# A change to a kernel

A Trainium2 kernel in Tile. Each change is traced through the code before it is run; then its result is given, and at the end why.

## The inputs

From the reference program:

~~~python
D_MODEL = 1024
BATCH = 1
SEQ = 1024
DEPTH = 2
DN_HEADS = 8
DN_DK = 64
DN_DV = 64
DN_CONV = 5
DN_CHUNK = 64
ATTN_HEADS = 8
ATTN_KV_HEADS = 2
ATTN_GROUP = ATTN_HEADS // ATTN_KV_HEADS
ATTN_HD = 64
WINDOW = 128
ATTN_BLOCK = 128
ATTN_SPAN = ATTN_BLOCK + 2 * WINDOW
D_FF = 4 * D_MODEL
NORM_EPS = 1e-6
DN_QK = DN_HEADS * DN_DK
DN_V = DN_HEADS * DN_DV
DN_CONV_CH = 2 * DN_QK + DN_V
ATTN_Q = ATTN_HEADS * ATTN_HD
ATTN_KV = ATTN_KV_HEADS * ATTN_HD
IN_SPLITS = (DN_QK, DN_QK, DN_V, DN_V, 4 * DN_HEADS, ATTN_Q, ATTN_KV, ATTN_KV, 2 * D_MODEL)
IN_COLS = 2 * DN_QK + 2 * DN_V + 4 * DN_HEADS + ATTN_Q + 2 * ATTN_KV + 2 * D_MODEL
kernel_name = "hybrid_gdn_swa_bidir_encoder"
_first_inputs = setup_inputs
_narrow_inputs = setup_inputs
~~~

The reference program's inputs, by name, type and shape:

~~~text
x: float32 [1, 1024, 1024]
w_in: float32 [2, 1024, 4896]
conv_w: float32 [2, 5, 1536]
a_log: float32 [2, 2, 8]
dt_bias: float32 [2, 2, 8]
dn_norm_w: float32 [2, 64]
attn_sink: float32 [2, 8]
w_up_a: float32 [2, 512, 1024]
w_up_b: float32 [2, 512, 1024]
w_out: float32 [2, 1024, 1024]
norm_mix_pre: float32 [2, 1024]
norm_mix_post: float32 [2, 1024]
norm_mlp_pre: float32 [2, 1024]
norm_mlp_post: float32 [2, 1024]
w_mlp_in: float32 [2, 1024, 4096]
w_mlp_out: float32 [2, 4096, 1024]
~~~

## The kernel

This version passes the check below. Parts that the changes do not touch are left out, as marked.

~~~python
import numpy as np
from contextlib import ExitStack
import concourse.bass as bass
import concourse.tile as tile
from concourse import mybir
from concourse._compat import with_exitstack
F32 = mybir.dt.float32
F32R = mybir.dt.float32r
BF16 = mybir.dt.bfloat16
AF = mybir.ActivationFunctionType
ALU = mybir.AluOpType
AX = mybir.AxisListType.X
PSUM = bass.MemoryType.PSUM
P = 128
S = 1024
D = 1024
NT = S // P
DEPTH = 2
NH = 8
NPAIR = 4
DFF = 4096
EPS = 1e-6
NEG = -1.0e4
MASKED = -1.0e30
PAIR_STEP = 2
PAIR_AT = (-2, 0, 2, 2, 4, 5)
# ... lines 27 to 33 stand in the diff
C_DQ, C_DK, C_DV, C_DZ, C_GT, C_AQ, C_AK, C_AV, C_GA, C_GB = (
    0, 512, 1024, 1536, 2048, 2080, 2592, 2720, 2848, 3872)
def shape_constants():
    m = np.arange(P)[:, None]
    j = np.arange(P)[None, :]
    same = (m // 64) == (j // 64)
    m0, m1 = m < 64, m >= 64
    j0, j1 = j < 64, j >= 64
    one = lambda c: c.astype(np.float32)
    mats = [
        one(same & (m <= j)),
        one(same & (m >= j)),
        one(m <= j),
# ... lines 47 to 54 left out
    tri = np.stack(mats, axis=1)
# ... lines 56 to 59 left out
    ident = np.eye(P, dtype=np.float32)
    return ident, tri.astype(np.float32), bias.astype(np.float32)
@with_exitstack
def trunk(ctx, tc, x, w_in, conv_w, a_log, dt_bias, dn_norm_w, attn_sink, w_up_a, w_up_b, w_out,
# ... lines 64 to 66 left out
    V, A, G, T, SY = nc.vector, nc.scalar, nc.gpsimd, nc.tensor, nc.sync
    pool = lambda name, bufs=1, **k: tc.tile_pool(name=name, bufs=bufs, reuse_waits="tile", **k)
    def tap(name, ap):
        if taps is not None and name in taps:
            SY.dma_start(taps[name], ap)
    cst = ctx.enter_context(tc.tile_pool(name="cst", bufs=1))
# ... lines 73 to 81 left out
    def ps_mm(name, tag=None):
        if tag is None:
            tag = mm_tags[mm_n[0] % len(mm_tags)]
            mm_n[0] += 1
        return psm.tile([P, 512], F32, tag=tag, bufs=1 if tag == "d" else 2, name=name)
    def ps_ax(name, tag=None):
        if tag is None:
            tag = ("a", "b", "a", "b", "c")[ax_n[0] % 5]
            ax_n[0] += 1
        return psx.tile([P, 512], F32, tag=tag, bufs=1 if tag == "c" else 2, name=name)
    ident = cst.tile([P, P], F32, name="ident")
    SY.dma_start(ident, c_ident)
    mhalf = cst.tile([P, 16], F32, name="mhalf")
    V.memset(mhalf, -0.5)
    cw = cst.tile([P, 12, 2 * 5], F32, name="cw")
    nsink = cst.tile([P, 2, NH], F32, name="nsink")
    dnw = cst.tile([P, 2, 64], F32, name="dnw")
    dtb = cst.tile([P, 2, 16], F32, name="dtb")
    rate = cst.tile([P, 2, 16], F32, name="rate")
    def params():
        SY.dma_start(nsink, attn_sink.partition_broadcast(P))
        SY.dma_start(dnw, dn_norm_w.partition_broadcast(P))
        SY.dma_start(dtb, dt_bias.rearrange("l d h -> l (d h)").partition_broadcast(P))
        SY.dma_start(rate, a_log.rearrange("l d h -> l (d h)").partition_broadcast(P))
# ... lines 106 to 111 stand in the diff
            V.tensor_tensor(dst_lo, src, dst_hi, ALU.subtract)
        else:
            A.activation(dst_hi, src, AF.Copy, scale=scale)
            V.scalar_tensor_tensor(dst_lo, src, scale, dst_hi, ALU.mult, ALU.subtract)
    def weight_unit(wp, src, kk, n, name, tag="whl", scale=None):
        st = wp.tile([P, 1024], F32, tag="st", bufs=3, name="st_" + name)
        SY.dma_start(st[:, :kk * n].rearrange("p (k n) -> p k n", n=n), src)
        w = wp.tile([P, 2, 1024], F32R, tag=tag, bufs=5, name="w_" + name)
        split(w[:, 0, :kk * n], w[:, 1, :kk * n], st[:, :kk * n], scale)
# ... lines 121 to 135 stand in the diff
        ss = pl.tile([P, 1], F32, tag="nss", bufs=2, name="nss")
        A.activation(xn, xt, AF.Square, accum_out=ss)
        r = rstd_of(pl, ss, 1, 1.0 / D, "n")
        V.scalar_tensor_tensor(xn, xt, r[:, 0:1], wrow, ALU.mult, ALU.mult)
        dst = halves[t // 4]
        c0 = (t % 4) * P
        for q in range(2):
            ps = ps_ax("ps_nT")
            for k in range(4):
                T.transpose(ps[:, k * P:(k + 1) * P], xn[:, (4 * q + k) * P:(4 * q + k + 1) * P], ident)
            pv = ps.rearrange("p (k n) -> p k n", n=P)
            split(dst[:, 0, 4 * q:4 * q + 4, c0:c0 + P], dst[:, 1, 4 * q:4 * q + 4, c0:c0 + P], pv)
    def wrow_tile(pl, src, name):
        w = pl.tile([P, D], F32, tag="wrow", bufs=2, name=name)
        SY.dma_start(w, src.partition_broadcast(P))
# ... lines 151 to 153 left out
    for l in range(depth):
        last_layer = l == depth - 1
        dr = lambda shape, name, dt=F32: tc.dram_tile(shape, dt, name=f"{name}_{l}")
        Zd = dr([S, 512], "Zd")
        TMd = [dr([NPAIR, NT, P, P], f"TM{j}") for j in range(2)]
        GR = [dr([2, NT, NH, P], f"GR{k}") for k in range(2)]
        LKd = [dr([NT, P, NPAIR, 512], f"LK{d}") for d in range(2)]
        XDd = [[dr([64, 32, 32], f"XD{p}{d}") for d in range(2)] for p in range(NPAIR)]
        YDd = [[dr([64, 32, 32], f"YD{p}{d}") for d in range(2)] for p in range(NPAIR)]
        Yd = [dr([NPAIR, NT, P, P], f"Y{d}") for d in range(2)]
        Vvd = dr([NPAIR, NT, P, P], "Vv")
        OBd = [[dr([4, P, 2 * P], f"OB{kv}{hf}") for hf in range(2)] for kv in range(2)]
        TGd = [[dr([P, S], f"TG{g}{c}") for c in range(8)] for g in range(2)]
        MBd = [dr([P, S], f"MB{c}") for c in range(8)]
# ... lines 168 to 170 left out
        with pool(f"W12_{l}") as wp:
            wp_bufs = dict(tag="whl")
            dec = wp.tile([P, 2, NPAIR, NT], F32, name="dec")
            def traced_unit(loads, width, name):
                st = wp.tile([P, 1024], F32, tag="st", bufs=2, name="st_" + name)
                for o, n, src in loads:
                    SY.dma_start(st[:, :width].rearrange("p (k n) -> p k n", n=n[0])[:, :, o:o + n[1]], src)
                w = wp.tile([P, 2, 1024], F32R, tag="whl", bufs=3, name="w_" + name)
# ... lines 179 to 219 left out
            with pool(f"P1_{l}") as p1, ExitStack() as outer, ExitStack() as inner:
# ... lines 221 to 227 left out
                KDt = p1.tile([P, 2, NPAIR, NT, 2], F32, name="KDt")
# ... lines 229 to 272 left out
                for t, ps in formB("zB"):
                    z_out(ps, 176, 336, t)
                    A.copy(gsb[:, t, :], ps[:, 176:208])
                    pv = ps[:, 208:336].rearrange("p (a d) -> p a d", d=64)
                    split(Vs[:, t, :, 0, :], Vs[:, t, :, 1, :], pv)
                def key_unit():
                    hi, lo = win_unit("ak")
                    for hf in range(2):
                        ps = formA(hi, lo, hf, "ps_ak")
                        cs = slice(512 * hf, 512 * hf + 512)
# ... lines 283 to 302 left out
                if l == 0:
# ... lines 304 to 309 left out
                    V.tensor_scalar(cw, pc[:, :120].rearrange("p (c k) -> p c k", k=10), 0.5, None, ALU.mult)
# ... lines 311 to 314 left out
                dsd = pa.tile([P, 1024], F32, tag="c4", bufs=C4_BUFS, name="dsd")
                tri = [tri_a[:, m] for m in range(8)] + [dsc[:, 0:P], dsc[:, P:2 * P]]
                y, ab, sp = (dsc[:, 256 * i:256 * (i + 1)].rearrange("p (t c) -> p t c", c=32) for i in (1, 2, 3))
                Gt = dsd[:, 0:128].rearrange("p (d t h) -> p d t h", d=2, t=NT)
                LBt = dsd[:, 128:256].rearrange("p (d t h) -> p d t h", d=2, t=NT)
                GLt = dsd[:, 256:512]
                GRt = dsd[:, 512:768]
                V.tensor_tensor(y[:, :, 0:16], gsb[:, :, 0:16],
                                dtb[:, l].unsqueeze(1).to_broadcast([P, NT, 16]), ALU.add)
                V.tensor_scalar(y[:, :, 16:32], gsb[:, :, 16:32], -1.0, None, ALU.mult)
                V.scalar_tensor_tensor(ab, y, -1.0, y, ALU.mult, ALU.max)
                A.activation(ab, ab, AF.Exp, scale=-1.0)
                A.activation(ab, ab, AF.Ln, bias=1.0)
                V.scalar_tensor_tensor(sp, y, 0.0, ab, ALU.max, ALU.add)
                for d in range(2):
                    V.tensor_tensor(Gt[:, d], sp[:, :, 8 * d:8 * d + 8],
                                    rate[:, l, 8 * d:8 * d + 8].unsqueeze(1).to_broadcast([P, NT, 8]), ALU.mult)
                    V.tensor_scalar(LBt[:, d], sp[:, :, 16 + 8 * d:24 + 8 * d], -1.0, None, ALU.mult)
                V.tensor_scalar(Gt, Gt, -1.0, None, ALU.mult)
                pg = ps_ax("ps_g")
                for kind in range(2):
                    for d in range(2):
                        T.matmul(pg[:, (2 * kind + d) * 64:(2 * kind + d + 1) * 64], lhsT=tri[2 * kind + d],
                                 rhs=Gt[:, d].rearrange("p t h -> p (t h)"), start=True, stop=True)
                A.copy(GLt, pg[:, :256])
                pr = ps_ax("ps_gr")
                for kind in range(2):
                    T.transpose(pr[:, kind * P:(kind + 1) * P], GLt[:, kind * P:(kind + 1) * P], ident)
                A.copy(GRt, pr[:, :256])
                for kind in range(2):
                    SY.dma_start(GR[kind].rearrange("d t h i -> (d t h) i"), GRt[:, kind * P:(kind + 1) * P])
                pcs = ps_ax("ps_c")
                for d in range(2):
                    gv = Gt[:, d].rearrange("p t h -> p (t h)")
                    lb = LBt[:, d].rearrange("p t (r h) -> p t r h", h=2)
                    for m in range(3):
                        sl = slice((3 * d + m) * 64, (3 * d + m + 1) * 64)
                        lhs = tri[4 + 2 * d + m] if m < 2 else tri[8 + d]
                        T.matmul(pcs[:, sl], lhsT=lhs, rhs=gv, start=True, stop=True)
                        src = pcs[:, sl].rearrange("p (t r h) -> p t r h", t=NT, h=2)
# ... lines 355 to 360 stand in the diff
                        ps = formA(hi, lo, hf, "ps_gt")
                        tg_ = p1.tile([P, 512], F32, tag="ev", bufs=2, name="tg")
                        A.activation(tg_, ps, AF.Tanh, scale=0.5)
                        SY.dma_start(TGd[g][c][:, 512 * hf:512 * hf + 512], tg_)
                        yield
                def conv_tile(c, name):
                    hi, lo = win_unit(name)
                    pad = pa.tile([P, S + 4], F32, tag="pad", bufs=2, name="pad")
                    G.memset(pad[:, 0:2], 0.0)
                    G.memset(pad[:, S + 2:S + 4], 0.0)
                    for hf in range(2):
                        ps = formA(hi, lo, hf, "ps_cv")
                        A.copy(pad[:, 2 + 512 * hf:2 + 512 * (hf + 1)], ps)
                    cv = pa.tile([P, S], F32, tag="c4", bufs=C4_BUFS, name="cv")
                    wv = cw[:, c, 5 * l:5 * l + 5]
                    A.activation(cv, pad[:, 0:S], AF.Copy, scale=wv[:, 0:1])
                    for j in range(1, 5):
                        V.scalar_tensor_tensor(cv, pad[:, j:j + S], wv[:, j:j + 1], cv, ALU.mult, ALU.add)
                    th = pa.tile([P, S], F32, tag="c4", bufs=C4_BUFS, name="th")
                    A.activation(th, cv, AF.Tanh)
                    V.scalar_tensor_tensor(th, th, 1.0, cv, ALU.add, ALU.mult)
# ... lines 382 to 386 left out
                def attn_scores(kv, qb):
                    s0, s1 = max(0, qb - 1), min(NT, qb + 2)
                    w = (s1 - s0) * P
                    b0 = (s0 - qb + 1) * P
                    qs_ = slice(qb * P, qb * P + P)
                    ks_ = slice(s0 * P, s1 * P)
# ... lines 393 to 396 left out
                    for g in range(4):
                        ps = ps_ax("ps_s", "a")
                        T.matmul(ps[:, :w], lhsT=Qk[:, g, qs_], rhs=Kk[kv][:, 0, ks_], start=True, stop=False)
                        T.matmul(ps[:, :w], lhsT=Qk[:, g, qs_], rhs=Kk[kv][:, 1, ks_], start=False, stop=True)
                        sc = pa.tile([P, 3 * P], F32, tag="sc", bufs=SC_BUFS, name="sc")
                        V.tensor_tensor_reduce(out=sc[:, :w], in0=ps[:, :w], in1=biasb[:, b0:b0 + w],
                                               op0=ALU.add, op1=ALU.max, scale=0.125 * 2.0 ** -(4 * kv + g + 1), scalar=-3.0e38,
# ... lines 404 to 418 left out
                def attn_out(kv, qb, scs):
# ... lines 420 to 422 left out
                    pv = ps_ax("ps_pv", "c")
# ... lines 424 to 444 left out
                def attention(kv):
                    prev = None
                    for qb in range(NT):
                        scs = None
                        for r_ in attn_scores(kv, qb):
                            scs = r_
                            yield
                        if prev is not None:
                            yield from attn_out(*prev)
                        prev = (kv, qb, scs)
                    yield from attn_out(*prev)
                def conv_unit(nm):
                    j, p = "qkv".index(nm[1]), int(nm[2])
                    th = conv_tile(4 * j + p, nm)
                    tm = pa.tile([P, NT, P], F32, tag="c4", bufs=C4_BUFS, name="tm")
                    for q in range(2):
                        ps = ps_mm("ps_tm", "d")
                        for k in range(4):
                            T.transpose(ps[:, k * P:(k + 1) * P], th[:, (4 * q + k) * P:(4 * q + k + 1) * P], ident)
                        tq = tm[:, 4 * q:4 * q + 4, :]
                        A.copy(tq, ps.rearrange("p (t c) -> p t c", c=P))
                        if j == 2:
                            continue
                        sq = pa.tile([P, 512], F32, tag="sq", bufs=1, name="sq")
                        A.activation(sq, ps, AF.Square)
                        ss = pa.tile([P, 8], F32, tag="l2s", bufs=2, name="l2s")
                        V.tensor_reduce(ss, sq.rearrange("p (g d) -> p g d", d=64), op=ALU.add, axis=AX)
                        r = rstd_of(pa, ss, 8, 1.0, "l2")
                        if j == 0:
                            V.tensor_scalar(r, r, 0.125, None, ALU.mult)
                        tq = tq.rearrange("p t (h d) -> p (t h) d", d=64)
                        V.tensor_tensor(tq, tq, r.unsqueeze(2).to_broadcast([P, 8, 64]), ALU.mult)
                    SY.dma_start((TMd[j][p] if j < 2 else Vvd[p]).rearrange("t p c -> p t c"), tm)
                def dense(units):
                    for nm, _ in units:
                        if nm[0] == "a":
                            yield from query_unit(int(nm[2]))
                        else:
                            conv_unit(nm)
                            yield
                mm_tags[:] = ["m"]
                drain(dense(queries[:2]))
                weave(attention(0), dense(convs[:6]), each=(ATT_EACH, 1))
                drain(dense(queries[2:]))
                weave(attention(1), dense(convs[6:]), each=(ATT_EACH, 1))
# ... lines 490 to 496 stand in the diff
                def pair_load(p):
                    for j in (1, 0):
                        tms[p, j] = p1b.tile([P, NT, P], F32, tag="tm", bufs=TM_BUFS, name="tm")
                        SY.dma_start(tms[p, j], TMd[j][p].rearrange("t p c -> p t c"))
                pair_load(0)
                la_slots = [ct[:, 0:1024], ct[:, 1024:2048]]
                la_n = [0]
                Xt = ct[:, 2048:3072].rearrange("p (j i) -> p j i", i=32)
                Lraw = p1b.tile([P, 32, 32], F32, name="Lraw")
                Lxs = [ct[:, 3072:4096].rearrange("p (j i) -> p j i", i=32), p1b.tile([P, 32, 32], F32, name="Lx1")]
                Xis = [ct[:, 4096:5120].rearrange("p (i c) -> p i c", c=32), p1b.tile([P, 32, 32], F32, name="Xi1")]
                tmpx = ct[:, 5120:5376]
                Yts = [ct[:, 5376:6400].rearrange("p (a i) -> p a i", i=64),
# ... lines 510 to 514 left out
                def pair_prep(p):
                    KQ = KQs[p]
                    for q in range(2):
                        for j, tm in enumerate((tms[p, 1], tms[p, 0])):
                            ps = ps_ax("ps_kq")
                            for k in range(4):
                                T.transpose(ps[:, k * P:(k + 1) * P], tm[:, 4 * q + k, :], ident)
                            A.copy(KQ[:, 4 * q:4 * q + 4, j, :], ps.rearrange("p (t c) -> p t c", c=P))
                    for tg in range(4):
                        ts_ = slice(2 * tg, 2 * tg + 2)
                        es = []
                        for d in range(2):
                            g2 = p1b.tile([P, 4, P], F32, tag="gcb", bufs=4, name="g2")
                            SY.dma_start(g2, GR[0][d, ts_, 2 * p:2 * p + 2, :].partition_broadcast(P))
                            for ih in range(2):
                                gv = g2[:, :, 64 * ih:64 * ih + 64]
                                cv_ = Ct[:, d, ih, p, ts_].rearrange("p t h -> p (t h)")
                                G.tensor_tensor(gv, gv, cv_.unsqueeze(2).to_broadcast([P, 4, 64]), ALU.add)
                            sg = 1 if d == 0 else -1
                            G.affine_select(out=g2, in_=g2, pattern=[[0, 4], [sg, P]], compare_op=ALU.is_ge,
                                            fill=NEG, base=0, channel_multiplier=-sg)
                            A.activation(g2, g2, AF.Exp)
                            es.append(g2)
                        las = []
                        for d in range(2):
                            las.append(la_slots[la_n[0] % 2].rearrange("p (t h a i) -> p t h a i", t=2, h=2, a=2))
                            la_n[0] += 1
                        for h in range(2):
                            hs = slice(64 * h, 64 * h + 64)
# ... lines 544 to 555 left out
                def pair_gather(p):
                    Lx, Xi = Lxs[p % 2], Xis[p % 2]
                    for d in range(2):
                        for b in range(4):
                            src = LKd[d][:, 32 * b:32 * b + 32, p, :].rearrange(
# ... lines 561 to 597 left out
                def pair_merge(p):
                    for d in range(2):
                        Yt, Xs, O32, Psb = Yts[d], Xss[d], O32s[d], Psbs[d]
                        pp_ = ps_ax("ps_P")
                        py_ = ps_ax("ps_Y")
                        ppv = pp_.rearrange("p (a i) -> p a i", i=32)
                        pyv = py_.rearrange("p (a i) -> p a i", i=32)
                        for c in range(2):
                            bx, by = 2 * c + d, 2 * c + 1 - d
                            rx, ry = slice(32 * bx, 32 * bx + 32), slice(32 * by, 32 * by + 32)
                            for a in range(16):
                                T.matmul(ppv[ry, a, :], lhsT=O32[rx, a, :], rhs=Xs[rx, a, :], start=True, stop=True)
                            A.activation(Psb[ry], ppv[ry], AF.Copy, scale=-1.0)
                        for c in range(2):
                            bx, by = 2 * c + d, 2 * c + 1 - d
                            rx, ry = slice(32 * bx, 32 * bx + 32), slice(32 * by, 32 * by + 32)
                            cy = 32 * (by % 2)
                            for a in range(16):
                                T.matmul(pyv[rx, a, :], lhsT=Psb[ry, a, :], rhs=Yt[ry, a, cy:cy + 32],
                                         start=True, stop=True)
                            V.tensor_copy(Yt[rx, :, cy:cy + 32], pyv[rx])
                        for h in range(2):
                            SY.dma_start(Yd[d][p, :, :, 64 * h:64 * h + 64].rearrange("t p i -> p t i"),
                                         Yt[:, 8 * h:8 * h + 8, :])
                todo = []
                for p in range(NPAIR):
                    for fn, at in zip((pair_load, pair_prep, pair_gather, pair_inverse, pair_fetch, pair_merge), PAIR_AT):
                        if (fn, p) != (pair_load, 0):
                            todo.append((PAIR_STEP * p + at, p, fn))
                todo.sort(key=lambda e: e[:2])
                for i, (nm, _) in enumerate(gates[:-2]):
                    while todo and todo[0][0] <= i:
                        _, p, fn = todo.pop(0)
                        fn(p)
                    drain(gate_unit(int(nm[1]), int(nm[2])))
                for hf in range(2):
                    for nm, _ in gates[-2:]:
                        drain(gate_unit(int(nm[1]), int(nm[2]), (hf,)))
                for _, p, fn in todo:
                    fn(p)
                inner.close()
                p2 = inner.enter_context(pool(f"P2_{l}"))
# ... lines 640 to 796 stand in the diff
                mT = [act_tile(1, "mT0"), act_tile(2, "mT1")]
                for c2_ in range(4):
                    w_ = up_unit(f"ua{c2_}")
                    for cc in range(2):
                        c = 2 * c2_ + cc
                        for hf in range(2):
                            ps = up_mm(w_, cc, oaT, hf, "ps_ua")
                            ta = p3.tile([P, 512], F32, tag="ta", bufs=6, name="ta")
                            SY.dma_start(ta, TGd[0][c][:, 512 * hf:512 * hf + 512])
                            mb = p3.tile([P, 512], F32, tag="mb", bufs=6, name="mb")
                            SY.dma_start(mb, MBd[c][:, 512 * hf:512 * hf + 512])
                            V.scalar_tensor_tensor(ta, ta, 1.0, ps, ALU.add, ALU.mult)
                            G.tensor_tensor(ta, ta, mb, ALU.add)
                            split(mT[hf][:, 0, c, :], mT[hf][:, 1, c, :], ta, 0.5)
        with pool(f"W45_{l}") as wp:
            h2T = [None, None]
            with pool(f"P4_{l}") as p4:
# ... lines 814 to 816 left out
                for hf in range(2):
                    h2T[hf] = act_tile(hf, f"h2T{hf}")
                    mos = [p4.tile([P, D], F32, tag="mo", bufs=5, name="mo") for _ in range(4)]
                    sss = [p4.tile([P, 2], F32, tag="mss", bufs=6, name="mss") for _ in range(4)]
                    for ch in range(2):
                        units = [weight_unit(wp, wo[:, 2 * u:2 * u + 2, 512 * ch:512 * ch + 512], 2, 512, f"wo{u}")
                                 for u in range(4)]
                        for tq in range(4):
                            t = 4 * hf + tq
                            ps = ps_mm("ps_wo")
                            for k in range(8):
                                uh, ul = units[k // 2]
                                mm3(ps, mT[hf][:, 0, k, tq * P:(tq + 1) * P], mT[hf][:, 1, k, tq * P:(tq + 1) * P],
# ... lines 830 to 833 left out
                            A.activation(jk, ps, AF.Square, accum_out=sss[tq][:, ch:ch + 1])
                            if ch == 1:
                                finish_rows(tc, nc, p4, t, mos[tq], sss[tq], wpost, wpre, x_src, X1d, h2T,
                                            rstd_of, norm_to_T)
            with pool(f"P5_{l}") as p5:
                acc = block(2, [P, NT, D], F32, "acc")
                w1v = w_mlp_in[l].rearrange("(k p) f -> p k f", p=P)
                NG = DFF // 256
                def mlp_in(fs):
                    us, ws = [], []
                    for f in fs:
                        ws.append(weight_unit(wp, w1v[:, :, f * P:(f + 1) * P], 8, P, f"w1_{f}"))
                        us.append(p5.tile([P, 2, S], F32R, tag="u", bufs=4, name="u"))
# ... lines 847 to 862 left out
                def mlp_out(g, us):
# ... lines 864 to 868 left out
                    for t in range(NT):
                        for ch in range(2):
                            cs = slice(512 * ch, 512 * ch + 512)
# ... lines 872 to 885 left out
                def mlp_finish(t):
# ... lines 887 to 890 left out
                    ss = p5.tile([P, 1], F32, tag="fss", bufs=2, name="fss")
# ... lines 892 to 902 left out
                first = mlp_in(range(4))
# ... lines 904 to 909 left out
def drain(g):
    for _ in g:
        pass
def weave(*gens, each):
    gens = [[g, n] for g, n in zip(gens, each)]
    while gens:
        for e in list(gens):
            for _ in range(e[1]):
                if next(e[0], StopIteration) is StopIteration:
                    gens.remove(e)
                    break
def finish_rows(tc, nc, pl, t, mo, ss2, wpost, wpre, x_src, x_dst, halves, rstd_of, norm_to_T):
    V, SY = nc.vector, nc.sync
    xt = pl.tile([P, D], F32, tag="xt", bufs=2, name="xt4")
    SY.dma_start(xt, x_src[t * P:(t + 1) * P, :])
    ss = pl.tile([P, 1], F32, tag="ms1", bufs=2, name="ms1")
# ... lines 926 to 934 left out
def kernel(**inputs):
# ... lines 936 to 942 left out
    def add(name, a):
        arrays[f"in_{name}_dram"] = a
        args.append(nc.dram_tensor(f"in_{name}_dram", a.shape, _mybir.dt.from_np(a.dtype), kind="ExternalInput").ap())
# ... lines 946 to 949 left out
    for i, (shape, dtype) in enumerate(_OUTS):
        dt = _mybir.dt.from_np(_np.dtype(dtype))
        args.append(nc.dram_tensor(f"out_{i}_dram", shape, dt, kind="ExternalOutput").ap())
# ... lines 953 to 957 left out
~~~

## The check

Each version is built for the chip and then run in the instruction-level simulator with its race detector on. The run must end, and the outputs must be finite and agree with the reference within bounds. A version can fail by a data race, a semaphore race, a deadlock, NaN or inf, wrong values, a read of memory that it has not written, or a refusal by the build. The simulator fills memory that was never written with NaN and refuses most reads of bytes that still belong to an earlier tile. Tile gives a tile its slot at its first write; tiles of one tag take their slots in the order in which the code first writes them, while other ready work may be reordered; a deadlock over slots is found when the kernel is built.

## Change 1, to the kernel above

~~~diff
--- before.py
+++ after.py
@@ -27,7 +27,10 @@
 TM_BUFS = 2
 KQ_BUFS = 2
 ATT_EACH = 6
-UP_EACH = 12
+FILL = (8, 0, 0, 1, 3, 2, 1)
+TB_BUFS = 3
+T2_BUFS = 3
+VN_BUFS = 2
 PT_BUFS = 2
 C4_BUFS = 5
 SC_BUFS = 8
@@ -106,6 +109,13 @@
         V.tensor_scalar(nsink, nsink, -1.0, None, ALU.mult)
         V.tensor_scalar(dnw, dnw, 0.5, None, ALU.mult)
         A.activation(rate, rate, AF.Exp)
+    class InOrder:
+        def __init__(self, eng):
+            self.eng = eng
+        def __getattr__(self, op):
+            f = getattr(self.eng, op)
+            return lambda *a, **k: tc.keep_in_program_order(f(*a, **k))
+    Vo, Ao, Go, To, SYo = (InOrder(e) for e in (V, A, G, T, SY))
     def split(dst_hi, dst_lo, src, scale=None):
         if scale is None:
             A.copy(dst_hi, src)
@@ -121,15 +131,15 @@
         hi = w[:, 0, :kk * n].rearrange("p (k n) -> p k n", n=n)
         lo = w[:, 1, :kk * n].rearrange("p (k n) -> p k n", n=n)
         return hi, lo
-    def mm3(o, lh, ll, rh, rl, first, last):
-        T.matmul(o, lhsT=lh, rhs=rh, start=first, stop=False)
-        T.matmul(o, lhsT=lh, rhs=rl, start=False, stop=False)
-        T.matmul(o, lhsT=ll, rhs=rh, start=False, stop=last)
-    def rstd_of(pl, ss, n, inv, tagp, post=None):
+    def mm3(o, lh, ll, rh, rl, first, last, eng=T):
+        eng.matmul(o, lhsT=lh, rhs=rh, start=first, stop=False)
+        eng.matmul(o, lhsT=lh, rhs=rl, start=False, stop=False)
+        eng.matmul(o, lhsT=ll, rhs=rh, start=False, stop=last)
+    def rstd_of(pl, ss, n, inv, tagp, engines=(V, G)):
         ms = pl.tile([P, n], F32, tag=tagp + "ms", bufs=2, name=tagp + "ms")
-        V.tensor_scalar(ms, ss, inv, EPS, ALU.mult, ALU.add)
+        engines[0].tensor_scalar(ms, ss, inv, EPS, ALU.mult, ALU.add)
         r = pl.tile([P, n], F32, tag=tagp + "rs", bufs=2, name=tagp + "rs")
-        G.tensor_tensor(r, ms, mhalf[:, :n], ALU.pow)
+        engines[1].tensor_tensor(r, ms, mhalf[:, :n], ALU.pow)
         return r
     def norm_to_T(pl, xt, wrow, halves, t, tag, tagb):
         xn = pl.tile([P, D], F32, tag=tag, bufs=tagb, name="xn")
@@ -355,6 +365,13 @@
                         dst = (Ct[:, d, m] if m < 2 else KDt[:, d]).rearrange("p r t h -> p t r h")
                         V.tensor_tensor(dst, src, lb, ALU.add)
                 A.activation(KDt, KDt, AF.Exp)
+                pd = ps_ax("ps_dec")
+                for m in (2, 8):
+                    T.matmul(pd[:, 0:P], lhsT=tri[m], rhs=dsd[:, 0:P], start=(m == 2), stop=(m == 8))
+                for h in range(2):
+                    src = pd[64 * h:64 * h + 64, 0:P].rearrange("p (d t r h) -> p d t r h", d=2, t=NT, h=2)[..., h]
+                    for d in range(2):
+                        A.activation(dec[64 * h:64 * h + 64, d].rearrange("p r t -> p t r"), src[:, d], AF.Exp)
                 def gate_unit(g, c, halves=(0, 1)):
                     hi, lo = win_unit(f"g{g}{c}")
                     for hf in halves:
@@ -490,7 +507,8 @@
                 mm_tags[:] = ["m", "m", "d"]
                 inner.close()
                 pk = outer.enter_context(pool(f"PK_{l}"))
-                KQs = [pk.tile([P, NT, 2, P], F32, name=f"KQ{p}") for p in range(NPAIR)]
+                KQall = pk.tile([P, NPAIR, NT, 2, P], F32, name="KQ")
+                KQs = [KQall[:, p] for p in range(NPAIR)]
                 p1b = inner.enter_context(pool(f"P1b_{l}"))
                 ct = block(2, [P, 8192], F32, f"ct_{l}")
                 tms = {}
@@ -640,157 +658,223 @@
                 obT = block(0, [P, 2, 4, S], F32R, "obT")
                 cb = block(1, [P, 8192], F32, f"cb_{l}")
                 ca = block(2, [P, 8192], F32, f"ca_{l}")
-                slots = [cb[:, 0:4096], cb[:, 4096:8192], ca[:, 0:4096]]
-                oacc = ca[:, 4096:8192].rearrange("p (t c) -> p t c", c=512)
+                slots = [c[:, 0:6144] for c in (ca, cb)]
+                oaccs = [c[:, 6144:8192].rearrange("p (t c) -> p t c", c=512) for c in (ca, cb)]
                 for hf in range(2):
                     for kv in range(2):
                         for q in range(2):
-                            ob = p2.tile([P, 512], F32, tag="t2", bufs=3, name="ob")
+                            ob = p2.tile([P, 512], F32, tag="tb", bufs=TB_BUFS, name="ob")
                             SY.dma_start(ob.rearrange("p (b c) -> p b c", b=2),
                                          OBd[kv][hf][2 * q:2 * q + 2].rearrange("b p c -> p b c"))
                             c0 = 512 * hf + 256 * q
                             dst = [obT[:, h, 2 * kv:2 * kv + 2, c0:c0 + 256].rearrange("p a (b i) -> p b a i", i=P)
                                    for h in range(2)]
                             split(dst[0], dst[1], ob.rearrange("p (b a i) -> p b a i", b=2, a=2))
-                Sbd = [p2.tile([P, 2, NPAIR, P], F32, name=f"Sbd{i}") for i in range(2)]
-                for i in range(2):
-                    G.memset(Sbd[i], 0.0)
+                St = p2.tile([P, 2, NPAIR, 64], F32, name="St")
+                G.memset(St, 0.0)
+                hss = [slice(0, 64), slice(64, 128)]
+                heads = [(p, h) for p in range(NPAIR) for h in range(2)]
+                oacc = lambda t: oaccs[t // 4][:, t % 4, :]
+                rows = lambda x: x.rearrange("r p c -> p r c")
+                tile_of = lambda step, d: step if d == 0 else NT - 1 - step
+                seen, kqes = set(), {}
                 def finish_o(t):
-                    o = oacc[:, t, :]
+                    o = oacc(t)
                     ov = o.rearrange("p (h c) -> p h c", c=64)
-                    zs = p2.tile([P, 512], F32, tag="t2", bufs=3, name="zs")
-                    SY.dma_start(zs, Zd[t * P:(t + 1) * P, :])
-                    sq = p2.tile([P, 512], F32, tag="t2", bufs=3, name="osq")
-                    A.activation(sq, o, AF.Square)
+                    zs = p2.tile([P, 512], F32, tag="t2", bufs=T2_BUFS, name="zs")
+                    SYo.dma_start(zs, Zd[t * P:(t + 1) * P, :])
+                    yield
+                    sq = p2.tile([P, 512], F32, tag="t2", bufs=T2_BUFS, name="osq")
+                    Ao.activation(sq, o, AF.Square)
                     ss = p2.tile([P, NH], F32, tag="oss", bufs=2, name="oss")
-                    V.tensor_reduce(ss, sq.rearrange("p (h c) -> p h c", c=64), op=ALU.add, axis=AX)
-                    r = rstd_of(p2, ss, NH, 1.0 / 64, "o")
-                    V.tensor_tensor(ov, ov, r.unsqueeze(2).to_broadcast([P, NH, 64]), ALU.mult)
-                    V.tensor_tensor(o, o, zs, ALU.mult)
-                seen = set()
-                def load_step(n):
-                    step, d = n // 2, n % 2
-                    t = step if d == 0 else NT - 1 - step
-                    sl_ = slots[n % 3]
-                    rows = lambda x: x.rearrange("r p c -> p r c")
-                    o, views = 0, {}
-                    eg = p2.tile([P, NPAIR, P], F32, tag="eg", bufs=2, name="eg")
-                    for h in range(2):
-                        SY.dma_start(eg[64 * h:64 * h + 64], GR[1][d, t].rearrange("(r h) i -> h r i", h=2)[h].partition_broadcast(64))
-                    for nm, w_, src in (("kb", 384, None), ("v", 128, rows(Vvd[:, t])),
-                                        ("y", 128, rows(Yd[d][:, t]))):
-                        views[nm] = sl_[:, o:o + 4 * w_].rearrange("p (r c) -> p r c", c=w_)
-                        o += 4 * w_
-                        if src is not None:
-                            SY.dma_start(views[nm], src)
-                    A.activation(eg, eg, AF.Exp)
-                    V.tensor_copy(dec[:, d, :, t], eg[:, :, P - 1 if d == 0 else 0])
-                    kb = views["kb"]
-                    for p in range(NPAIR):
-                        G.tensor_tensor(kb[:, p, 0:256].rearrange("p (a i) -> p a i", a=2), KQs[p][:, t],
-                                        eg[:, p].unsqueeze(1).to_broadcast([P, 2, P]), ALU.mult)
-                    kd = kb[:, :, 256:384]
-                    SY.dma_start(kd, TMd[1][:, t].rearrange("r p c -> p r c"))
-                    kd = kd.rearrange("p r (h c) -> p r h c", h=2)
-                    G.tensor_tensor(kd, kd, KDt[:, d, :, t].unsqueeze(3).to_broadcast([P, NPAIR, 2, 64]), ALU.mult)
+                    Vo.tensor_reduce(ss, sq.rearrange("p (h c) -> p h c", c=64), op=ALU.add, axis=AX)
+                    r = rstd_of(p2, ss, NH, 1.0 / 64, "o", (Vo, Go))
+                    Go.tensor_tensor(o, o, zs, ALU.mult)
+                    yield
+                    Vo.tensor_tensor(ov, ov, r.unsqueeze(2).to_broadcast([P, NH, 64]), ALU.mult)
+                def blocks(step):
+                    b = slots[step % 2].rearrange("p (d x) -> p d x", d=2)
+                    part = lambda o, n, c: b[:, :, o:o + n].rearrange("p d (r c) -> p d r c", c=c)
+                    return part(0, 512, P), part(512, 512, P), part(1024, 512, P), part(1536, 512, 64), part(2048, 1024, P)
+                def load_step(step, d):
+                    t = tile_of(step, d)
+                    v, y, kd, l10, at = (x[:, d] for x in blocks(step))
                     lk = LKd[d][t].rearrange("p r (h a i) -> p (r h) a i", h=2, a=2)
                     lc = 64 - 64 * d
-                    views["l"] = sl_[:, o:o + 512].rearrange("p (r i) -> p r i", i=64)
-                    SY.dma_start(views["l"], lk[:, :, 0, lc:lc + 64])
-                    o += 512
-                    views["a"] = sl_[:, o:o + 1024].rearrange("p (r i) -> p r i", i=P)
-                    SY.dma_start(views["a"], lk[:, :, 1, :])
-                    return views
-                loaded = {}
-                def scan_step(n):
-                    for m in range(n, min(n + 2, 2 * NT)):
-                        if m not in loaded:
-                            loaded[m] = load_step(m)
-                    step, d = n // 2, n % 2
-                    t = step if d == 0 else NT - 1 - step
-                    vw = loaded.pop(n)
-                    kb, vv, yv, l10, at = vw["kb"], vw["v"], vw["y"], vw["l"], vw["a"]
-                    sb, sn = Sbd[step % 2][:, d], Sbd[(step + 1) % 2][:, d]
-                    f, s = (slice(0, 64), slice(64, 128)) if d == 0 else (slice(64, 128), slice(0, 64))
-                    hss = [slice(0, 64), slice(64, 128)]
-                    pr = ps_ax("ps_scR")
-                    pv = ps_ax("ps_scV")
-                    R = pr.rearrange("p (r c) -> p r c", c=P)
-                    Vp = pv.rearrange("p (r c) -> p r c", c=P)
-                    SU = pv[:, 0:256].rearrange("p (r c) -> p r c", c=64)
-                    rs = p2.tile([P, NPAIR, P], F32, tag="rs", bufs=2, name="rs")
-                    vn = p2.tile([P, NPAIR, P], F32, tag="vn", bufs=2, name="vn")
+                    eg = p2.tile([P, NPAIR, P], F32, tag="eg", bufs=2, name="eg")
+                    SYo.dma_start(v, rows(Vvd[:, t]))
+                    for h in range(2):
+                        SYo.dma_start(eg[64 * h:64 * h + 64],
+                                      GR[1][d, t].rearrange("(r h) i -> h r i", h=2)[h].partition_broadcast(64))
+                    SYo.dma_start(y, rows(Yd[d][:, t]))
+                    SYo.dma_start(l10, lk[:, :, 0, lc:lc + 64])
+                    SYo.dma_start(kd, TMd[1][:, t].rearrange("r p c -> p r c"))
+                    SYo.dma_start(at, lk[:, :, 1, :])
+                    kqes[step, d] = eg
+                def prep_step(step, d):
+                    t, eg = tile_of(step, d), kqes[step, d]
+                    kqe = p2.tile([P, NPAIR, 2, P], F32, tag="kqe", bufs=2, name="kqe")
+                    Ao.activation(eg, eg, AF.Exp)
+                    Go.tensor_tensor(kqe, KQall[:, :, t], eg.unsqueeze(2).to_broadcast([P, NPAIR, 2, P]), ALU.mult)
+                    kd = blocks(step)[2][:, d].rearrange("p r (h c) -> p r h c", h=2)
+                    Go.tensor_tensor(kd, kd, KDt[:, d, :, t].unsqueeze(3).to_broadcast([P, NPAIR, 2, 64]), ALU.mult)
+                    kqes[step, d] = kqe
+                def scan_step(step):
                     last = step == NT - 1
-                    for p in range(NPAIR):
-                        T.matmul(R[:, p], lhsT=kb[:, p, 0:128], rhs=sb[:, p], start=True, stop=True)
+                    sb = sn = St
+                    ts_ = [tile_of(step, d) for d in range(2)]
+                    kqe = [kqes.pop((step, d)) for d in range(2)]
+                    vv, yv, kd, l10, at = blocks(step)
+                    halves = [(hss[0], hss[1]), (hss[1], hss[0])]
+                    R, VP, O = [], [], []
+                    for h in range(2):
+                        R.append(ps_ax("ps_scR", "a").rearrange("p (d r c) -> p d r c", d=2, c=64))
+                        VP.append(ps_ax("ps_scV", "b"))
+                    Vp = [x.rearrange("p (h r c) -> p h r c", h=2, c=64) for x in VP]
+                    SU = [x[:, 0:256].rearrange("p (r c) -> p r c", c=64) for x in VP]
+                    rs = p2.tile([P, 2, 2, NPAIR, 64], F32, tag="rs", bufs=1, name="rs")
+                    vn = p2.tile([P, 2, 2, NPAIR, 64], F32, tag="vn", bufs=VN_BUFS, name="vn")
+                    if step > 0:
+                        for d in range(2):
+                            for p, h in heads:
+                                To.matmul(R[h][:, d, p], lhsT=kqe[d][hss[h], p, 0, :], rhs=sb[hss[h], d, p],
+                                          start=True, stop=True)
+                        for h in range(2):
+                            Vo.tensor_tensor(rs[:, h], vv[:, :, :, hss[h]], R[h], ALU.subtract)
+                    else:
+                        for h in range(2):
+                            Vo.tensor_copy(rs[:, h], vv[:, :, :, hss[h]])
+                    yield
+                    for p, h in heads:
+                        for d, (f, s) in enumerate(halves):
+                            To.matmul(Vp[d][f, h, p], lhsT=yv[f, d, p, hss[h]], rhs=rs[f, h, d, p], start=True, stop=True)
+                    for d, (f, s) in enumerate(halves):
+                        Ao.copy(vn[f, :, d], Vp[d][f])
+                    yield
+                    O.append(ps_ax("ps_scO", "c").rearrange("p (d r c) -> p d r c", d=2, c=64))
+                    O.append(ps_mm("ps_scO", "d").rearrange("p (d r c) -> p d r c", d=2, c=64))
+                    if step > 0:
+                        for d in range(2):
+                            for p, h in heads:
+                                To.matmul(O[h][:, d, p], lhsT=kqe[d][hss[h], p, 1, :], rhs=sb[hss[h], d, p],
+                                          start=((d, p) == (0, 0)), stop=False)
                     if not last:
-                        V.tensor_tensor(sn, sb, dec[:, d, :, t].unsqueeze(2).to_broadcast([P, NPAIR, P]), ALU.mult)
-                    V.tensor_tensor(rs, vv, R, ALU.subtract)
+                        for d in range(2):
+                            Go.tensor_tensor(sn[:, d], sb[:, d],
+                                             dec[:, d, :, ts_[d]].unsqueeze(2).to_broadcast([P, NPAIR, 64]), ALU.mult)
                     yield
-                    for part, first in ((f, True), (s, False)):
-                        if not first:
-                            for p in range(NPAIR):
-                                for h, hs in enumerate(hss):
-                                    T.matmul(R[s, p, hs], lhsT=l10[f, 2 * p + h, :], rhs=vn[f, p, hs],
-                                             start=True, stop=True)
-                            V.tensor_tensor(rs[s], rs[s], R[s], ALU.subtract)
-                            yield
-                        for p in range(NPAIR):
-                            for h, hs in enumerate(hss):
-                                T.matmul(Vp[part, p, hs], lhsT=yv[part, p, hs], rhs=rs[part, p, hs],
-                                         start=True, stop=True)
-                        A.copy(vn[part], Vp[part])
-                        yield
+                    for p, h in heads:
+                        for d, (f, s) in enumerate(halves):
+                            To.matmul(Vp[d][s, h, p], lhsT=l10[f, d, 2 * p + h, :], rhs=vn[f, h, d, p], start=True, stop=True)
+                    for d, (f, s) in enumerate(halves):
+                        Vo.tensor_tensor(rs[s, :, d], rs[s, :, d], Vp[d][s], ALU.subtract)
+                    yield
+                    for p, h in heads:
+                        for d, (f, s) in enumerate(halves):
+                            To.matmul(Vp[d][s, h, p], lhsT=yv[s, d, p, hss[h]], rhs=rs[s, h, d, p], start=True, stop=True)
+                    for d, (f, s) in enumerate(halves):
+                        Ao.copy(vn[s, :, d], Vp[d][s])
+                    yield
                     if not last:
-                        for p in range(NPAIR):
-                            for h, hs in enumerate(hss):
-                                T.matmul(SU[hs, p], lhsT=kb[:, p, 256 + 64 * h:320 + 64 * h], rhs=vn[:, p, hs],
-                                         start=True, stop=True)
-                        for h, hs in enumerate(hss):
-                            V.tensor_tensor(sn[hs, :, hs], sn[hs, :, hs], SU[hs], ALU.add)
-                    for p in range(NPAIR):
-                        T.matmul(R[:, p], lhsT=kb[:, p, 128:256], rhs=sb[:, p], start=True, stop=False)
-                        for h, hs in enumerate(hss):
-                            T.matmul(R[:, p, hs], lhsT=at[:, 2 * p + h, :], rhs=vn[:, p, hs], start=False,
-                                     stop=(h == 1))
-                    od = oacc[:, t, :]
-                    if t in seen:
-                        V.tensor_tensor(od, pr, od, ALU.add)
-                        finish_o(t)
-                    else:
-                        A.copy(od, pr)
-                    seen.add(t)
+                        for d in range(2):
+                            for p, h in heads:
+                                To.matmul(SU[d][hss[h], p], lhsT=kd[:, d, p, hss[h]], rhs=vn[:, h, d, p],
+                                          start=True, stop=True)
+                            Vo.tensor_tensor(sn[:, d], sn[:, d], SU[d], ALU.add)
                     yield
-                def scan():
-                    for n in range(2 * NT):
-                        yield from scan_step(n)
+                    for d in range(2):
+                        for p, h in heads:
+                            To.matmul(O[h][:, d, p], lhsT=at[:, d, 2 * p + h, :], rhs=vn[:, h, d, p],
+                                      start=(step == 0 and (d, p) == (0, 0)), stop=((d, p) == (1, NPAIR - 1)))
+                    for d, t in enumerate(ts_):
+                        od = oacc(t).rearrange("p (r h c) -> p h r c", h=2, c=64)
+                        for h in range(2):
+                            if t in seen:
+                                Vo.tensor_tensor(od[:, h], O[h][:, d], od[:, h], ALU.add)
+                            else:
+                                Ao.copy(od[:, h], O[h][:, d])
+                        seen.add(t)
                 def up_unit(name):
                     return unit(name).rearrange("p a (k n) -> p a k n", n=256)
-                def up_mm(w_, cc, src, hf, name):
-                    ps = ps_mm(name)
+                def up_steps(w_, cc, src, hf, name, eng=T):
+                    ps = ps_mm(name, "m")
+                    cs, hs = slice(cc * P, (cc + 1) * P), slice(512 * hf, 512 * hf + 512)
                     for k in range(4):
-                        cs = slice(cc * P, (cc + 1) * P)
-                        hs = slice(512 * hf, 512 * hf + 512)
-                        mm3(ps, w_[:, 0, k, cs], w_[:, 1, k, cs], src[:, 0, k, hs], src[:, 1, k, hs], k == 0, k == 3)
+                        mm3(ps, w_[:, 0, k, cs], w_[:, 1, k, cs], src[:, 0, k, hs], src[:, 1, k, hs], k == 0, k == 3, eng)
+                        yield ps
+                def up_mm(*a):
+                    *_, ps = up_steps(*a)
                     return ps
                 def upb():
-                    for c2_ in range(4):
-                        w_ = up_unit(f"ub{c2_}")
-                        for cc in range(2):
-                            c = 2 * c2_ + cc
-                            for hf in range(2):
-                                ps = up_mm(w_, cc, obT, hf, "ps_ub")
-                                tb = p2.tile([P, 512], F32, tag="t2", bufs=3, name="tb")
-                                SY.dma_start(tb, TGd[1][c][:, 512 * hf:512 * hf + 512])
-                                V.scalar_tensor_tensor(tb, tb, 1.0, ps, ALU.add, ALU.mult)
-                                SY.dma_start(MBd[c][:, 512 * hf:512 * hf + 512], tb)
+                    tbs = []
+                    def gate_load():
+                        i = len(tbs)
+                        if i < 16:
+                            tbs.append(p2.tile([P, 512], F32, tag="tb", bufs=TB_BUFS, name="tb"))
+                            SYo.dma_start(tbs[i], TGd[1][i // 2][:, 512 * (i % 2):512 * (i % 2) + 512])
+                    for _ in range(TB_BUFS - 1):
+                        gate_load()
+                    for i in range(16):
+                        c, hf = i // 2, i % 2
+                        w_ = up_unit(f"ub{c // 2}")
+                        for n, ps in enumerate(up_steps(w_, c % 2, obT, hf, "ps_ub", To)):
+                            if n < 3:
                                 yield
-                weave(scan(), upb(), each=(UP_EACH, 1))
+                        tb = tbs[i]
+                        Vo.scalar_tensor_tensor(tb, tb, 1.0, ps, ALU.add, ALU.mult)
+                        SYo.dma_start(MBd[c][:, 512 * hf:512 * hf + 512], tb)
+                        gate_load()
+                        yield
+                filler = upb()
+                def fill(n):
+                    for _ in range(n):
+                        next(filler, None)
+                for step in range(2):
+                    for d in range(2):
+                        load_step(step, d)
+                        if step == 0:
+                            prep_step(step, d)
+                fill(FILL[0])
+                prev, fin = None, []
+                for step in range(NT):
+                    cur = scan_step(step)
+                    next(cur)
+                    if prev is not None:
+                        drain(prev)
+                        if step + 1 < NT:
+                            load_step(step + 1, 0), load_step(step + 1, 1)
+                        if step - 1 >= NT // 2:
+                            fin = [finish_o(tile_of(step - 1, e)) for e in range(2)]
+                            for g in fin:
+                                next(g)
+                    fill(FILL[1])
+                    next(cur), fill(FILL[2])
+                    next(cur), fill(FILL[3])
+                    if step + 1 < NT:
+                        prep_step(step + 1, 0), prep_step(step + 1, 1)
+                    next(cur)
+                    for g in fin:
+                        next(g)
+                    fill(FILL[4])
+                    next(cur), fill(FILL[5])
+                    next(cur)
+                    for g in fin:
+                        drain(g)
+                    fin = []
+                    fill(FILL[6])
+                    prev = cur
+                drain(prev)
+                fin = [finish_o(tile_of(NT - 1, e)) for e in range(2)]
+                for g in fin:
+                    next(g)
+                drain(filler)
+                for g in fin:
+                    drain(g)
                 oaT = block(0, [P, 2, 4, S], F32R, "oaT")
                 for t in (3, 4, 2, 5, 1, 6, 0, 7):
                     ps = ps_ax("ps_oT")
                     for k in range(4):
-                        T.transpose(ps[:, k * P:(k + 1) * P], oacc[:, t, k * P:(k + 1) * P], ident)
+                        T.transpose(ps[:, k * P:(k + 1) * P], oacc(t)[:, k * P:(k + 1) * P], ident)
                     split(oaT[:, 0, :, t * P:(t + 1) * P], oaT[:, 1, :, t * P:(t + 1) * P],
                           ps.rearrange("p (k i) -> p k i", i=P))
             with pool(f"P3_{l}", side="right") as p3:
~~~

### Trace

1. Hunks in order.
 - Constants: `UP_EACH` goes; `FILL`, `TB_BUFS=3`, `T2_BUFS=3` and `VN_BUFS=2` arrive.
 - `InOrder` wraps five engines.
 - `mm3` gains `eng`; `rstd_of` gains `engines` and loses `post`.
 - `dec` is now built from two matmuls into a `ps_ax` bank.
 - Four KQ tiles become views of `KQall`.
 - Scan: new slot layout, one state tile `St`, both directions per step, new PSUM tags, and fills of `upb`.

2. Helpers. The old `rstd_of` body never read `post`, and the printed calls pass five arguments. `V`, `G` and `T` exist before the defaults are evaluated. `tc.keep_in_program_order` has no printed definition, so its existence and return value cannot be shown.

3. Does `dec` keep its value?
 - Before, it was exp of `GR[1]` at column 127 (d=0) or 0 (d=1). With `tri[2]` (m<=j) and its mirror, both are the sum over all 128 rows.
 - Now `tri[2]` and `tri[8]` accumulate over `dsd[:, 0:P]`, which is `Gt` in (d t h) order.
 - The content of `tri[8]` is left out. Its use for `KDt`, d=0, is the decay from j to the tile end, hence m>j; the two sum to ones.
 - Rows 64h take head h of pair r, matching the old `"(r h) i -> h r i"`. `src[:, d]` is (t, r), as is the rearranged `dec`.
 - The start matmul covers all 128 columns and the second accumulates on them. The values agree.

4. The extra `ps_ax` call shifts the rotation a,b,a,b,c by one. `pair_merge` holds two consecutive tiles; c never follows c, so no tag needs two of one buffer.

5. `KQall` is 4·8·2·128·4 = 32 KiB, the old total. `KQs[p]` keeps shape [P, NT, 2, P]. `kqe` takes `KQall[:, :, t]`, shape [P,4,2,128], against `eg` broadcast over axis 2. The shapes match, all in SBUF, which GpSimd may read.

6. Slots. 6144 columns give two directions of 3072: v 0–511, y 512–1023, kd 1024–1535, l10 1536–2047, at 2048–3071. `oaccs` take 6144–8191, four tiles of 512. Nothing overlaps.

7. Is each step loaded before use, and no slot overwritten early?
 - Steps 0 and 1 are loaded up front, and step 0 is prepared.
 - Iteration 1 drains step 0, then loads step 2 into slot 0; step 0's last reads (`at`, `vn`) were issued in that drain.
 - Iteration 4 loads step 5 after draining step 3. Iteration 6 loads step 7; iteration 7 loads nothing.
 - `prep_step(step+1)` follows the third `next(cur)`, after the O matmuls read the current `kqe`. Two `kqe` buffers therefore suffice.
 - `eg` for step 2 is written after `eg` for step 1 was read in iteration 0's prep.

8. Yield count in `scan_step`: rs, first vn, sn scaling, rs subtract, second vn, SU: six. The loop calls `next(cur)` six times; the tail comes by `drain(prev)`. No StopIteration escapes.

9. Can slots deadlock with the tail deferred past the next step's first part?
 - That part writes R (tag a, two) and rs (one buffer). The previous rs was last read by the second y matmuls, before the tail.
 - VP (b, two) is next written after the drain, and its last read, SU, precedes it.
 - O uses c and d, one each; the next first write is in the third part, after the tail read the old pair.
 - vn has two buffers.
 - t2: zs0, zs1, osq0, then osq1 takes a slot whose readers are issued earlier.
 - tb: two preloads, and each later load follows the store of tile i.
 - Every release precedes the waiting write in program order, so the ordering wrapper adds no cycle.

10. State. `sb = sn = St`. R and O read it, then `Go.tensor_tensor(sn[:, d], sb[:, d], ...)` scales in place, then SU is added. The tail does not read St. At step 0 St is the memset zero and R, O state terms are skipped. The R tiles of step 0 are never written, hence take no slot by the stated rule.

11. Row tiles and banks. The Trainium skill's PSUM page says two row tiles must not write one bank × quadrant together.
 - R: head h uses rows `hss[h]` and bank `R[h]`, so they are separate.
 - First y: d=0 on rows 0–63 goes to VP0, d=1 on rows 64–127 to VP1.
 - l10: rows f into partitions s of VP[d], waiting through `vn[f]`.
 - Second y: rows s into the same place, waiting through `rs[s]`, which V formed after reading l10's result. It is ordered.
 - SU uses all 128 rows after both vn copies.
 - O[h]: state matmuls on rows h, then `at` with K=128, which waits on vn, produced after intervening matmuls. TensorE matmuls complete in program order.

12. Accumulation bits. O[h] holds eight column groups. `start=((d, p) == (0, 0))` occurs once per h and first in the loop. That PSUM page says the start clears the bank's bits on written quadrants; later groups then overwrite, and `at` adds. At step 0 the `at` matmuls play that role, again (0,0) first. Could the scheduler move a disjoint-column matmul ahead of the start? All are `To`, kept in program order, which closes it if the wrapper does what its name says. SU and VP matmuls all start and stop singly, with no group open there.

13. Shapes. `rs[:, h]`, `vv[:, :, :, hss[h]]` and `R[h]` are all [P,2,4,64]. `vn[f, :, d]` and `Vp[d][f]` are [64,2,4,64]. `od[:, h]` and `O[h][:, d]` are [P,4,64]. VectorE takes one PSUM tensor each time. `SU[d][hss[h], p]` is 64×64 against `St[hss[h], d, p]`, the old diagonal block.

14. Output norm. `finish_o` squares o before multiplying by zs, then by r: the same product. Step 4 completes tiles 4 and 3, each seen at step 3; their finish starts in iteration 5 after `drain(prev)`. Tiles 7 and 0 finish after the loop, before the transposes.

15. `upb` calls `up_unit("ub0")` four times where it was called once. The body of `unit` is left out. The gates already ask for the last two names twice each, alternating, through `win_unit`, which suggests a kept entry. Steps: 16·4 = 64 yields against 8+8·7 = 64 fills; `drain(filler)` ends it. In P3, `*_, ps = up_steps(*a)` runs all four k.

16. Space. P2 changes by St −6, tb +6, kqe +8, vn +4 KiB, rs equal: about +12 KiB. The total cannot be formed; P1b, sitting on the same PK, holds at least tm 8, gcb 8 and three 4 KiB tiles plus more, so the peak may well lie elsewhere.

17. Weighing. No fault is shown. The riskiest new access is the single start over a shared O bank, closed by the first-in-loop start issued through `To`. What remains uncertain is unseen: `unit` under repeated calls, the SBUF total, and the ordering call. The forecast is a pass.

Verdict before the run: it passes the check (chance of passing: 82 in 100).

### Result

The version passed the check.

## Why change 1 passed

A near version deadlocked:

~~~text
DeadlockException: Deadlock detected!
Tile w_ua1_7436 (needed by I-7437, InstTensorCopy from kernel.py::121) is waiting for a slot of tag 'whl' of pool 'W12_0' (bufs=3); all of that tag's slots are held by w_ua0_7003, w_ub2_6321, w_ub3_6610.
Tile st_ua3_8045 (needed by I-8046, InstDMACopy from kernel.py::187) is waiting for a slot of tag 'st' of pool 'W12_0' (bufs=2); all of that tag's slots are held by st_ua1_7434, st_ua2_7956.
Tile osq_7312 (needed by I-7313, InstActivation from kernel.py::117) is waiting for a slot of tag 't2' of pool 'P2_0' (bufs=3); all of that tag's slots are held by osq_7308, zs_7306, zs_7310.
[cut]
~~~

From that version to this one:

~~~diff
--- before.py
+++ after.py
@@ -684,7 +684,7 @@
                     zs = p2.tile([P, 512], F32, tag="t2", bufs=T2_BUFS, name="zs")
                     SYo.dma_start(zs, Zd[t * P:(t + 1) * P, :])
+                    yield
                     sq = p2.tile([P, 512], F32, tag="t2", bufs=T2_BUFS, name="osq")
                     Ao.activation(sq, o, AF.Square)
-                    yield
                     ss = p2.tile([P, NH], F32, tag="oss", bufs=2, name="oss")
                     Vo.tensor_reduce(ss, sq.rearrange("p (h c) -> p h c", c=64), op=ALU.add, axis=AX)
@@ -758,5 +758,5 @@
                             for p, h in heads:
                                 To.matmul(O[h][:, d, p], lhsT=kqe[d][hss[h], p, 1, :], rhs=sb[hss[h], d, p],
-                                          start=True, stop=False)
+                                          start=((d, p) == (0, 0)), stop=False)
                     if not last:
                         for d in range(2):
@@ -784,8 +784,8 @@
                     yield
                     for d in range(2):
-                        t = ts_[d]
                         for p, h in heads:
                             To.matmul(O[h][:, d, p], lhsT=at[:, d, 2 * p + h, :], rhs=vn[:, h, d, p],
-                                      start=(step == 0), stop=True)
+                                      start=(step == 0 and (d, p) == (0, 0)), stop=((d, p) == (1, NPAIR - 1)))
+                    for d, t in enumerate(ts_):
                         od = oacc(t).rearrange("p (r h c) -> p h r c", h=2, c=64)
                         for h in range(2):
~~~

The easiest place to break was tag `t2`: three buffers, two interleaved `finish_o` generators, four tiles. In the passing version each first `next(g)` writes only `zs`. The second writes `osq` and issues its `Vo.tensor_reduce` and the `Go.tensor_tensor(o, o, zs, ALU.mult)` that reads `zs`. So zs0, zs1, osq0 fill the slots, and osq1 waits only for readers already issued.

In the near version the `yield` stood after `Ao.activation(sq, o, AF.Square)`. The first round wrote zs0, osq0, zs1 and then wanted osq1. The message shows exactly that: `osq_7312` waits while `osq_7308`, `zs_7306`, `zs_7310` hold `t2`. The reduce freeing osq0 came after scan work. The cycle is likely this: `Ao.copy` into `vn` is kept behind the osq1 activation, `Vo.tensor_tensor(rs[s, :, d]...)` needs that `vn`, and the reduce is kept behind it on the Vector queue. The `whl` and `st` waits likely follow. The message is cut, so the cycle is read from the code. The rule, three slots plus kept program order, comes from code and message.

Separately, `start=True` for each state group let later starts clear earlier groups' bits, so `at` would overwrite seven of eight state terms per bank (PSUM page). Not run: the near version gave no program. The passing version issues one start per bank.

On a chip. No chip run of this version is shown, and a pass in the simulator leaves that open.

The trace in hindsight. The forecast was right. Step 9 decided it: "zs0, zs1, osq0, then osq1 takes a slot whose readers are issued earlier" is the protection the near version lacked. Step 12 closed the start bits.

One slip, in step 2: "the printed calls pass five arguments". The changed `finish_o` passes six, ending in `(Vo, Go)`, which the new signature accepts.

The counts in steps 5, 6, 8, 15 and 16 hold: 32 KiB, 3072 columns, six yields, 64 fills, +12 KiB.

Step 3 guessed at `tri[8]`, step 15 at `unit`, step 16 at the space total, and steps 2 and 12 at `tc.keep_in_program_order`. The pass settles these for the build and the simulator. Step 9 did not examine `whl` or `st`, which the message also lists.

To carry over. When generators sharing one tag are interleaved and their engines are kept in program order, list first writes and last reads across the yields. At least one held slot's last reader must not depend on work queued behind the write that waits for a slot.
